# A change to a kernel

A Trainium2 kernel in raw Bass. Each change is traced through the code before it is run; then its result is given, and at the end why.

## The inputs

From the reference program:

~~~python
D_MODEL = 1024
BATCH = 1
SEQ = 256
DEPTH = 2
DEC_BATCH = 8
DEC_SEQ = 1
PAST_LEN = 256
PAGE_SIZE = 128
N_META = 16
N_EVEN = (DEPTH + 1) // 2
N_ODD = DEPTH // 2
D_SSM = D_MODEL // 2
SSM_GROUP = 16
N_SSM_GROUPS = D_SSM // SSM_GROUP
SSM_STATE = 64
N_HEADS = 8
HEAD_DIM = 64
D_ATT = N_HEADS * HEAD_DIM
N_IDX_HEADS = 8
IDX_DIM = 64
TOPK_MAX = 256
QBLOCK = 64
ROPE_THETA = 10000.0
POOL_WINDOWS = (2, 4, 8, 16)
POOL_GROUP_DIM = D_MODEL // len(POOL_WINDOWS)
POOL_HIST = max(POOL_WINDOWS) - 1
D_FF = 2816
N_EXPERTS = 8
TOP_K_EXPERTS = 2
D_FF_EXPERT = 3584
EPS = 1e-6
SPLITS = (D_SSM, D_SSM + D_ATT, D_SSM + 2 * D_ATT, D_SSM + 3 * D_ATT,
          D_SSM + 3 * D_ATT + N_IDX_HEADS * IDX_DIM,
          D_SSM + 3 * D_ATT + N_IDX_HEADS * IDX_DIM + IDX_DIM)
D_IN0 = SPLITS[-1] + N_IDX_HEADS
kernel_name = "hybrid_s5_dsa_pool_moe_step"
~~~

The reference program's inputs, by name, type and shape:

~~~text
x_prompt: float32 [1, 256, 1024]
x_sample: float32 [8, 1, 1024]
cache_k: float32 [1, 20, 128, 8, 64]
cache_v: float32 [1, 20, 128, 8, 64]
cache_kidx: float32 [1, 20, 128, 64]
page_table: int32 [8, 2]
state_ssm_re: float32 [1, 8, 32, 64]
state_ssm_im: float32 [1, 8, 32, 64]
state_pool: float32 [1, 8, 15, 1024]
meta_tokens: float32 [16, 1024]
norm_mix0: float32 [1, 1024]
w_in0: float32 [1, 1024, 2632]
q_norm: float32 [1, 64]
k_norm: float32 [1, 64]
ssm_lambda_re: float32 [1, 32, 64]
ssm_lambda_im: float32 [1, 32, 64]
ssm_log_dt: float32 [1, 32]
ssm_b_re: float32 [1, 32, 64, 16]
ssm_b_im: float32 [1, 32, 64, 16]
ssm_c_re: float32 [1, 32, 16, 64]
ssm_c_im: float32 [1, 32, 16, 64]
ssm_d: float32 [1, 512]
ssm_w_glu: float32 [1, 512, 512]
w_out0: float32 [1, 1024, 1024]
norm_ffn0: float32 [1, 1024]
ffn_w_gate: float32 [1, 1024, 2816]
ffn_w_up: float32 [1, 1024, 2816]
ffn_w_down: float32 [1, 2816, 1024]
norm_mix1: float32 [1, 1024]
pool_w: float32 [1, 4, 256, 256]
pool_scale: float32 [1, 1024]
norm_ffn1: float32 [1, 1024]
router_w: float32 [1, 1024, 8]
moe_w_gate: float32 [1, 8, 1024, 3584]
moe_w_up: float32 [1, 8, 1024, 3584]
moe_w_down: float32 [1, 8, 3584, 1024]
~~~

## The kernel

This version passes the check below. Parts that the changes do not touch are left out, as marked.

~~~python
import math
from contextlib import ExitStack
import numpy as np
import concourse.bass as bass
from concourse import mybir
F32 = mybir.dt.float32
I32 = mybir.dt.int32
U32 = mybir.dt.uint32
F32R = mybir.dt.float32r
ALU = mybir.AluOpType
ACT = mybir.ActivationFunctionType
AX = mybir.AxisListType
P = 128
D = 1024
C = D // P
NP_ = 272
NB = 8
T = NP_ + NB
TC = 3
TCN = [128, 128, 24]
QN = [128, 128, 16]
KN = [128, 256, 272]
H = 8
# ... lines 24 to 29 left out
FE = 3584
NE = 8
FC = FE // 512
# ... lines 33 to 39 left out
MAGIC = 12582912.0
WINDOWS = (2, 4, 8, 16)
NORM_AT = 1
# ... lines 43 to 49 stand in the diff
              ("c", NJ * 2 * 32)]
def offsets(cols):
    at, out = 0, {}
# ... lines 53 to 58 left out
PARAM_AT, PARAM_N = offsets(PARAM_COLS)
def shape_constants():
    c = np.zeros((P, CONST_N), np.float32)
    def put(name):
        a, n = CONST_AT[name]
        return c[:, a:a + n]
# ... lines 65 to 78 left out
    for tc in range(TC):
        t = tc * P + p
        init = np.where(np.arange(NP_)[None, :] <= t[:, None], 0.0, NEG)
        if tc == 2:
# ... lines 83 to 88 stand in the diff
        put("d8")[:, b * NB + b] = 1.0
        for half in range(2):
# ... lines 91 to 96 stand in the diff
MIXER_UNITS = ["u", "qi", "kw", "q", "k", "v", "glu", "wout0", "wout1"]
DENSE_UNITS = [f"ffn{i}" for i in range(FT // 2)] + [f"down{i}" for i in range(C)] + ["pool"]
UNITS = MIXER_UNITS + DENSE_UNITS
# ... lines 100 to 105 left out
def slot_before(n):
    earlier = [m for m in range(n) if slot_of(m) == slot_of(n)]
# ... lines 108 to 169 left out
def bank_uses(name):
    if name in SAMPLE_FILLS:
        return SAMPLE_FILLS.index(name) + 1
# ... lines 173 to 185 stand in the diff
PASSES_EXTRA = 4
PASSES = NE + PASSES_EXTRA
BLOCK = 1024
# ... lines 189 to 201 left out
PASS_BLOCKS = [(kind, j, q) for kind, j in PASS_UNITS for q in range(4)]
NBLK = len(PASS_BLOCKS)
PASS_BLOCK_AT = {b: n for n, b in enumerate(PASS_BLOCKS)}
# ... lines 205 to 212 stand in the diff
    with ExitStack() as ctx:
        sems = {}
        def sem(name):
            if name not in sems:
                sems[name] = ctx.enter_context(nc.semaphore(name))
            return sems[name]
        def sb(name, n, dt=F32):
            return ctx.enter_context(nc.sbuf_tensor(name, [P, n], dt))
        consts = sb("consts", CONST_KEPT)
        M2 = 14100
        small = sb("small", 1300)
        small_i = sb("small_i", 64, I32)
        expo = sb("expo", NJ, I32)
        with ExitStack() as early:
            low, params, xT, hT, ring = [early.enter_context(nc.sbuf_tensor(name, [P, n], F32)) for name, n in (
                ("low", M2), ("params", PARAM_N), ("xT", C * T), ("hT", C * T), ("ring", RING * SLOT))]
        WX_AT = PARAM_N - C * T
        UT_AT = SLOTS * SLOT + 2 * NJ * NP_ + 10 * NP_ + 2 * T + NB * 2 * HD + NB * 64 + T
        with ExitStack() as outs:
            qsr = outs.enter_context(nc.sbuf_tensor("qsr", [P, 2 * 512 + 32], F32R))
            outs.enter_context(nc.sbuf_tensor("under_wx", [P, M2 + WX_AT - 2 * 512 - 32], F32))
            wxr = outs.enter_context(nc.sbuf_tensor("wxr", [P, C * T], F32R))
            outs.enter_context(nc.sbuf_tensor("under_al", [P, PARAM_N - WX_AT + 4 * T], F32))
            alr = outs.enter_context(nc.sbuf_tensor("alr", [P, 4 * T], F32R))
            outs.enter_context(nc.sbuf_tensor("under_ul", [P, UT_AT], F32))
# ... lines 238 to 247 stand in the diff
        ybr = sb("ybr", 2 * D, F32R)
        sb("under_hT", PARAM_N + 2 * C * T - 2 * C * P - 2 * 2 * 512 - 2 * D)
        raw_w = sb("raw_w", PLACES * 2 * BLOCK)
        split = sb("split", PLACES * 2 * BLOCK, F32R)
        bank = [ctx.enter_context(nc.psum_tensor(f"bank{b}", [P, 512], F32)) for b in range(8)]
        bank_full = [sem(f"bank{b}_full") for b in range(8)]
        bank_free = [sem(f"bank{b}_free") for b in range(8)]
        slot_full = [sem(f"slot{s}_full") for s in range(SLOTS + 1)]
        def const(name):
            at, n = CONST_AT[name]
            return consts[:, at:at + n]
# ... lines 259 to 261 left out
        def carve(tensor, start):
            at = [start]
            def take(n):
                v = tensor[:, at[0]:at[0] + n]
                at[0] += n
                return v
# ... lines 268 to 277 left out
        tk, _ = carve(small, 0)
# ... lines 279 to 290 left out
        cur = tk(6)
        f16 = [tk(NJ) for _ in range(14)]
        tk, at = carve(low, 0)
# ... lines 294 to 325 left out
        tk, at = carve(ring, m1)
# ... lines 327 to 332 left out
        rope_c, rope_s = tabs[:, 0:T], tabs[:, T:2 * T]
        kin = tk(NB * 2 * HD).rearrange("p (b g d) -> p b g d", b=NB, g=2)
        qibd = tk(NB * 64)
# ... lines 336 to 341 left out
        tk, at = carve(ring, m1)
# ... lines 343 to 360 left out
        after = SLOT * RING - PLACES * 2 * BLOCK + FF_PLACES * 2 * BLOCK
# ... lines 362 to 364 left out
        tk, at = carve(low, 2 * FT * T)
# ... lines 366 to 368 left out
        tk, at = carve(low, 0)
# ... lines 370 to 372 left out
        tk, at = carve(low, FT * T + C * T + 6 * T)
# ... lines 374 to 381 left out
        hn4 = hnr[:, :].rearrange("p (r t d) -> p r t d", r=2, t=TC)
        pick = pickr[:, :].rearrange("p (t s) -> p t s", t=TC)
        yb3 = ybr[:, :].rearrange("p (r d) -> p r d", r=2)
        tk, at = carve(late, 0)
        acc = tk(TC * D).rearrange("p (t d) -> p t d", t=TC)
# ... lines 387 to 397 left out
        xrow = tk(D)
        sel, gate, slot_v, rk = [tk(TC * NE).rearrange("p (t e) -> p t e", t=TC) for _ in range(4)]
        pslot = tk((PASSES + 1) * TC).rearrange("p (i t) -> p i t", i=PASSES + 1)
        pgate = tk((PASSES + 1) * TC).rearrange("p (i t) -> p i t", i=PASSES + 1)
        pexp = tk(PASSES)
        cand = tk(TC * 16).rearrange("p (t b e) -> p t b e", t=TC, b=2)
        gcand = tk(TC * 16).rearrange("p (t b e) -> p t b e", t=TC, b=2)
        over, ranko = tk(16), tk(16)
# ... lines 406 to 411 stand in the diff
        g12 = tk(4 * TC).rearrange("p (k t) -> p k t", k=4)
# ... lines 413 to 418 stand in the diff
            eng.wait_ge(bank_free[bank_of(name)], bank_uses(name))
        def pass_filled(eng, name, i):
            b = PASS_BANK[name]
            eng.wait_ge(bank_full[b], FIRST_FILL[b] + len(PASS_FILLS[b]) * i + PASS_FILL_AT[name] + 1)
        def pass_emptied(eng, name, i):
            b = PASS_BANK[name]
            eng.wait_ge(bank_free[b], FIRST_FILL[b] + len(PASS_FILLS[b]) * i + PASS_FILL_AT[name] + 1)
        def past_filled(eng, name, i):
            b = PASS_BANK[name]
            assert PASS_FILL_AT[name] == len(PASS_FILLS[b]) - 1
            eng.wait_ge(bank_full[b], FIRST_FILL[b] + len(PASS_FILLS[b]) * i)
        def past_emptied(eng, name, i):
            b = PASS_BANK[name]
            assert PASS_FILL_AT[name] == len(PASS_FILLS[b]) - 1
            eng.wait_ge(bank_free[b], FIRST_FILL[b] + len(PASS_FILLS[b]) * i)
# ... lines 434 to 456 left out
        def _(sp):
            def to_slot(n, dst, src):
                sp.dma_start(dst, src).then_inc(slot_full[slot_of(n)], 16)
            def load_unit(n):
# ... lines 461 to 466 left out
                cols = {"u": 0, "q": 512, "k": 1024, "v": 1536, "qi": 2048}
# ... lines 468 to 489 left out
            sp.dma_start(pages[0:1, :], a["page_table"]).then_inc(sem("pages_in"), 16)
            sp.wait_ge(sem("x_in"), 16)
# ... lines 492 to 497 stand in the diff
                    for b in range(NB):
                        for g in range(2):
                            page = sp.value_load(pages[0:1, 2 * b + g:2 * b + g + 1], min_val=0, max_val=a["n_pool"] - 1)
# ... lines 501 to 508 left out
            sp.wait_ge(sem("rs_ready"), 2)
            sp.wait_ge(sem("last_state"), 1)
# ... lines 511 to 524 left out
            def expert_half(e, after, h):
                kind, j = PASS_UNITS[h // 2]
                k, s = h % 2, h % PLACES
                if kind == "down":
                    f = 4 * j + 2 * k
                    src = a["moe_down"].rearrange("e (f p) n -> p (e f) n", p=P)[:, bass.ds(e * (FE // P) + f, 2), :]
                else:
                    src = a["moe_" + kind][bass.ds(e, 1), k * 512:(k + 1) * 512, j * 512:(j + 1) * 512].rearrange(
# ... lines 533 to 553 left out
            sp.wait_ge(sem("count_ready"), 1)
# ... lines 555 to 571 left out
        def _(pool):
            done = [0]
            def link(ins):
                done[0] += 1
                ins.then_inc(sem("pool_step"), 1)
                pool.wait_ge(sem("pool_step"), done[0])
# ... lines 578 to 580 left out
            nc.gpsimd.memset(qibd, 0.0).then_inc(sem("zeroed"), 1)
# ... lines 582 to 651 left out
            for t in range(TC):
                pool.dma_start(o["kidx"][t * P:t * P + TCN[t], :], z3["kid"][0:TCN[t], t, :]).then_inc(sem("ki_out"), 16)
            filled(pool, ("y", 3))
            nc.gpsimd.memset(psbd, 0.0).then_inc(sem("probs_zeroed"), 1)
            for n in ("v", "k"):
                for t in range(TC):
                    name = (n if n == "v" else "kt", t)
                    emptied(pool, name)
                    pool.dma_start(o[n][t * P:t * P + TCN[t], :], z3[n][0:TCN[t], t, :]).then_inc(sem("kv_out"), 16)
            filled(pool, ("wout", C - 1))
            pool.dma_start(hist.rearrange("p c b r -> p (c b r)"), a["hist"]).then_inc(sem("hist_in"), 16)
            pool.wait_ge(sem("pooled"), len(WINDOWS))
            filled(pool, ("pool", C - 1))
# ... lines 665 to 670 stand in the diff
            def open_fill(name):
                if bank_uses(name) > 1:
                    pe.wait_ge(bank_free[bank_of(name)], bank_uses(name) - 1)
# ... lines 674 to 1074 left out
            def first_rows(half):
                b = PASS_BANK[("gather", half)]
                pe.wait_ge(bank_free[b], BEFORE_FILL[b])
# ... lines 1078 to 1080 left out
                last.then_inc(bank_full[b], 1)
            def first_turn(half):
                b = PASS_BANK[("gather", half)]
                pe.wait_ge(bank_free[b], BEFORE_FILL[b] + 1)
                for q in range(4):
# ... lines 1086 to 1091 stand in the diff
                    last = mm(bank[b][:, :], pickTr[:, t * P:(t + 1) * P], yb3[:, part, half * 512:(half + 1) * 512],
                              start=(part == 0), stop=(part == 1))
                last.then_inc(bank_full[b], 1)
# ... lines 1095 to 1097 left out
            pe.wait_ge(sem("pick_ready"), 1)
# ... lines 1099 to 1104 left out
            for half in range(2):
                b = PASS_BANK[("y", half)]
                pe.wait_ge(bank_free[b], BEFORE_FILL[b])
# ... lines 1108 to 1116 stand in the diff
                    return bank[b]
                def pfull(name):
                    return bank_full[PASS_BANK[name]]
                def split_mm(outs, n, xs):
# ... lines 1121 to 1123 left out
                    for hi, lo, out, cols, start, stop in xs:
# ... lines 1125 to 1130 left out
                        if stop:
                            last.then_inc(outs, 1) if not isinstance(outs, dict) else last.then_inc(outs[cols.start], 1)
# ... lines 1133 to 1142 left out
                def hidden_T(j):
                    out = open_pass(("hT", j))
                    pass_emptied(pe, ("up", j), i)
# ... lines 1146 to 1165 stand in the diff
                    last.then_inc(pfull(("gather", half)), 1)
                for half in range(2):
                    past_emptied(pe, ("gather", half), i)
                for kind, j in PASS_UNITS:
# ... lines 1170 to 1173 left out
                    for q in range(4):
                        if kind == "down":
                            down_block(j, q)
                        else:
                            split_mm(pfull((kind, j)), PASS_BLOCK_AT[(kind, j, q)],
                                     [(xg4[:, 0, c, :], xg4[:, 1, c, :], out[:, :], slice(512 * (c % 2), 512 * (c % 2) + 512),
# ... lines 1180 to 1210 stand in the diff
            A = nc.scalar.activation
            first = PARAM_AT["h0r"][0]
            act.dma_start(params[:, 0:first], a["params"][:, 0:first]).then_inc(sem("params_in"), 16)
# ... lines 1214 to 1220 left out
            def root(k):
                filled(act, f"norm{k}")
                A(std, ps(f"norm{k}")[:, 0:T], ACT.Sqrt, bias=eps, scale=1.0 / D).then_inc(free(f"norm{k}"), 1)
# ... lines 1224 to 1228 left out
            act.wait_ge(sem("zeroed"), 1)
# ... lines 1230 to 1488 left out
            A(g12[:, 1, :], g12[:, 0, :], ACT.Exp).then_inc(sem("router_exp"), 1)
# ... lines 1490 to 1494 left out
                        copy_out(("xn", t, i), acc[0:n, t, i * 512:(i + 1) * 512], ps(("xn", t, i))[0:n, :])
            token_copies((0, 1))
            for half in range(2):
                b = PASS_BANK[("gather", half)]
                act.wait_ge(bank_full[b], BEFORE_FILL[b] + 1)
                A(xrow[:, half * 512:(half + 1) * 512], bank[b][:, :], ACT.Copy).then_inc(bank_free[b], 1)
            for half in range(2):
                b = PASS_BANK[("gather", half)]
                act.wait_ge(bank_full[b], BEFORE_FILL[b] + 2)
# ... lines 1504 to 1528 stand in the diff
                    if kind == "gate" and q == 3:
                        if j >= 2:
                            pass_emptied(act, ("up", j - 2), i)
                        pass_filled(act, ("gate", j), i)
                        b = PASS_BANK[("gate", j)]
# ... lines 1534 to 1545 stand in the diff
                    if (kind, j, q) == ("down", FC - 2, 2):
                        hidden_high(FC - 1)
                if another:
                    for n in range(AHEAD):
                        high_part(i + 1, n)
            n_last = act.value_load(exp_i[0:1, PASSES + 1:PASSES + 2], min_val=NE - 1, max_val=PASSES - 1)
# ... lines 1552 to 1557 stand in the diff
                  ACT.Copy).then_inc(sem("high_copied"), 1)
        @block.vector
        def _(dve):
            TT, TS, STT = nc.vector.tensor_tensor, nc.vector.tensor_scalar, nc.vector.scalar_tensor_tensor
            done = [0]
            def link(ins):
                done[0] += 1
                ins.then_inc(sem("dve_step"), 1)
                dve.wait_ge(sem("dve_step"), done[0])
            def norm(k, g):
                emptied(dve, f"norm{k}")
                link(nc.vector.reciprocal(rs, std))
                for c in range(C):
                    STT(h3[:, c, :], x3[:, c, :], g[:, c:c + 1], rs, ALU.mult, ALU.mult).then_inc(sem("normed"), 1)
# ... lines 1572 to 1673 left out
            for name in FILLS[FILL_NO[("qi", 0)]:FILL_NO[LOOP_END]]:
# ... lines 1675 to 1677 left out
                elif kind in ("qis", "qs", "ks"):
                    filled(dve, name)
                    TT(zs[:, name[1], :], ps(name)[:, 0:T], rope_s, ALU.mult).then_inc(free(name), 1)
                    if name == ("qis", 3):
                        rotate(qiT3, 0, name).then_inc(sem("qi_ready"), 1)
                        dve.wait_ge(sem("qi_ready"), 1)
                        dve.wait_ge(sem("zeroed"), 1)
                        for hh in range(2):
# ... lines 1686 to 1691 stand in the diff
                        link(rotate(qT3, 1, name))
                        root_inverse("qn", 0)
# ... lines 1694 to 1696 left out
                elif kind == "kis":
                    filled(dve, name)
                    TT(zs[0:HD, 0, :], ps(name)[0:HD, 0:T], rope_s[0:HD, :], ALU.mult).then_inc(free(name), 1)
# ... lines 1700 to 1709 left out
                elif kind in ("qe", "ke"):
                    dst = qT3 if kind == "qe" else kT3
# ... lines 1712 to 1872 left out
                TT(ffa[:, f % 2, :], ps(("gate", f))[:, 0:T], rs, ALU.mult).then_inc(free(("gate", f)), 1)
# ... lines 1874 to 1877 left out
                TT(ffa[:, 2 + f % 2, :], ps(("up", f))[:, 0:T], rs, ALU.mult).then_inc(free(("up", f)), 1)
# ... lines 1879 to 1950 left out
            TT(sel, sel, const("valid")[:, 0:TC].unsqueeze(2).to_broadcast([P, TC, NE]), ALU.mult).then_inc(sem("picked"), 1)
            dve.wait_ge(sem("picked"), 1)
            dve.wait_ge(sem("hn_zeroed"), 1)
            for t in range(TC):
                for i in range(2):
                    n, cols = TCN[t], slice(i * 512, (i + 1) * 512)
                    dve.wait_ge(sem("hn_high"), 2 * t + i + 1)
                    low_rows = hn4[0:n, 1, t, cols] if t < 2 else hn4[LOW_ROWS:LOW_ROWS + n, 0, t, cols]
                    STT(low_rows, ps(("h2n", t, i))[0:n, :], token_rs[0:n, t:t + 1], hn4[0:n, 0, t, cols].bitcast(F32),
                        ALU.mult, ALU.subtract).then_inc(free(("h2n", t, i)), 1)
# ... lines 1961 to 1963 left out
            link(TS(slot_v, slot_v, -1.0, None, ALU.add))
            link(nc.vector.tensor_copy(slot_v[LOW_ROWS:LOW_ROWS + 24, 2, :], slot_v[0:24, 2, :]))
# ... lines 1966 to 1971 stand in the diff
            nc.vector.tensor_tensor_scan(ranko, ones[:, 0:16], over, 0.0, ALU.mult, ALU.add).then_inc(free("rank"), 1)
            emptied(dve, "rank")
            TS(exp_i[:, PASSES:PASSES + 1], ranko[:, 15:16], float(NE), None, ALU.add)
            TS(exp_i[:, PASSES + 1:PASSES + 2], ranko[:, 15:16], float(NE - 1), None, ALU.add).then_inc(sem("count_ready"), 1)
# ... lines 1976 to 1982 left out
            def gathered_low(half):
                cs = slice(4 * half, 4 * half + 4)
                dve.wait_ge(sem("high_copied"), half + 1)
                TT(xg4[:, 1, cs, :], bank[PASS_BANK[("gather", half)]][:, :].rearrange("p (c s) -> p c s", c=4),
                   xg4[:, 0, cs, :].bitcast(F32), ALU.subtract).then_inc(bank_free[PASS_BANK[("gather", half)]], 1)
            for k in range(4):
# ... lines 1989 to 1995 stand in the diff
                for t in range(TC):
                    sv_ = src[:, t, :, :].rearrange("p b e -> p (b e)").unsqueeze(1).to_broadcast([P, 4, 16])
# ... lines 1998 to 2009 stand in the diff
            nc.vector.tensor_copy(exp_i[:, 0:PASSES], pexp).then_inc(sem("passes_ready"), 1)
            dve.wait_ge(sem("passes_ready"), 1)
            def add_scattered(k, b):
                t, half = k // 2, k % 2
                n = TCN[t]
                dst = acc[0:n, t, half * 512:(half + 1) * 512]
# ... lines 2016 to 2048 stand in the diff
                    if kind == "gate" and q == 3 and j > 0:
                        hidden_low(j - 1)
                    if kind == "up" and q == 3:
                        pass_emptied(dve, ("gate", j), i)
                        pass_filled(dve, ("up", j), i)
                        if j >= 2:
# ... lines 2055 to 2087 stand in the diff
    def per_channel(v):
        return v.reshape(-1, P).T
    x = np.concatenate([i["meta_tokens"], i["x_prompt"][0], i["x_sample"][:, 0]], axis=0)
    p = np.zeros((P, PARAM_N), f)
    def put(name, v):
        at, n = PARAM_AT[name]
        p[:, at:at + n] = v.reshape(-1, n)
# ... lines 2095 to 2148 left out
~~~

## The check

Each version is built for the chip and then run in the instruction-level simulator with its race detector on. The run must end, and the outputs must be finite and agree with the reference within bounds. A version can fail by a data race, a semaphore race, a deadlock, NaN or inf, wrong values, a read of memory that it has not written, or a refusal by the build. The simulator fills memory that was never written with NaN and refuses most reads of bytes that still belong to an earlier tile.

## Change 1, to the kernel above

~~~diff
--- before.py
+++ after.py
@@ -43,7 +43,7 @@
 GELU_C = math.sqrt(2.0 / math.pi)
 CONST_COLS = [("ident", 128), ("ones", 128), ("tri", 128), ("iota", 128), ("swap", 128), ("hsel", 14),
               ("init", 816), ("rsel", 64), ("m24", 24), ("d8", 64), ("rw", 64), ("valid", 4),
-              ("ecol", 16), ("hmask", H), ("bsel", NB), ("rope_c", T), ("rope_s", T)]
+              ("ecol", 16), ("tok", 2 * TC + 1), ("hmask", H), ("bsel", NB), ("rope_c", T), ("rope_s", T)]
 PARAM_COLS = [("g_mix0", C), ("g_ffn0", C), ("g_mix1", C), ("g_ffn1", C), ("pool_scale", C),
               ("d_skip", 4), ("lam_re", NJ), ("lam_im", NJ), ("log_dt", NJ), ("qg", HD), ("kg", HD),
               ("router", C * NE), ("h0r", NJ * NB), ("h0i", NJ * NB), ("b", 4 * 2 * 128),
@@ -83,6 +83,8 @@
             init[32:40] = np.where(np.arange(NP_)[None, :] < SK, 0.0, NEG)
         put("init")[:, tc * NP_:(tc + 1) * NP_] = init
         put("valid")[:, tc] = t < T
+        put("tok")[:, tc] = np.where(t < T, t, 0)
+        put("tok")[:, TC + tc] = np.where(t < T, t - 2 * T, 0)
     for b in range(NB):
         put("rsel")[32 + b, b * H:(b + 1) * H] = 1.0
         put("m24")[b * H:(b + 1) * H, 16 + b] = 1.0
@@ -91,6 +93,7 @@
             put("bsel")[HD * half + b * H:HD * half + (b + 1) * H, b] = 1.0
     for g, w in enumerate(WINDOWS):
         put("rw")[:, g * 16:g * 16 + w - 1] = w * (1.0 / np.arange(1, w, dtype=np.float32))
+    put("tok")[:, 2 * TC] = 2 * T + p
     put("hmask")[:] = (p[:, None] % H == np.arange(H)[None, :])
     put("ecol")[:] = np.tile(np.arange(NE), 2)[None, :]
     return c
@@ -173,13 +176,15 @@
     return FILL_NO[name] // BANKS + 1
 PASS_FILLS = [[("gate", j) for j in range(0, FC, 2)], [("up", j) for j in range(0, FC, 2)],
               [("gate", j) for j in range(1, FC, 2)] + [("gather", 1)], [("up", j) for j in range(1, FC, 2)],
-              [("scatter", 1), ("scatter", 3), ("hT", 0), ("scatter", 5)] + [("hT", j) for j in range(1, FC)],
-              [("y", 0)], [("y", 1)],
-              [("scatter", k) for k in (0, 2, 4)] + ["pickT", ("rows", 0), ("rows", 1), ("gather", 0)]]
+              [("hT", j) for j in range(FC)], [("y", 0)], [("y", 1)], ["slots", ("gather", 0)]]
+LAST_FILLS = [len(names) for names in PASS_FILLS]
+LAST_FILLS[2] -= 1
+LAST_FILLS[7] = 1
 PASS_BANK = {name: b for b, names in enumerate(PASS_FILLS) for name in names}
 PASS_FILL_AT = {name: k for names in PASS_FILLS for k, name in enumerate(names)}
 BEFORE_FILL = [sum(bank_of(n) == b for n in FILLS) for b in range(BANKS)] + [len(SAMPLE_FILLS)]
-AHEAD_FILLS = {PASS_BANK[name]: k for name, k in ((("gather", 0), 2), (("gather", 1), 2), (("y", 0), 1), (("y", 1), 1))}
+AHEAD_FILLS = {PASS_BANK[name]: k for name, k in ((("gather", 0), 2), (("gather", 1), 2), (("y", 0), 1), (("y", 1), 1),
+                                                   (("hT", 0), 1))}
 FIRST_FILL = [n + AHEAD_FILLS.get(b, 0) for b, n in enumerate(BEFORE_FILL)]
 GATHER_PARTS = [(0, 0), (0, 1), (1, 0), (1, 1), (2, 0)]
 LOW_ROWS = 32
@@ -205,8 +210,8 @@
 PASS_HALVES = NBLK // 2
 RAW_USES = PASS_HALVES // PLACES
 FIRST_HIGH, FIRST_LOW = 3, 4
-HIGH_ORDER = ([("y", 0), ("y", 1)] + [("hT", j) for j in range(FC - 1)] + [("gather", 0), ("gather", 1)]
-              + [("hT", FC - 1)])
+HIGH_ORDER = [("hT", j) for j in range(FC - 1)] + [("gather", 0), ("gather", 1), ("hT", FC - 1)]
+LAST_HIGHS = [("hT", j) for j in range(FC)]
 LAST_BANKS = (7, 4, 0, 1, 2, 3)
 HIGH_AT = {name: k for k, name in enumerate(HIGH_ORDER)}
 def hybrid_step(nc, a, o):
@@ -238,10 +243,14 @@
             ulr = outs.enter_context(nc.sbuf_tensor("ulr", [P, 4 * T], F32R))
         with ExitStack() as middle:
             hffr = middle.enter_context(nc.sbuf_tensor("hffr", [P, 2 * FT * T], F32R))
+        LATE_N = M2 - 2 * TC * D - 2 * TC * P
+        with ExitStack() as moved:
+            rows_sum = moved.enter_context(nc.sbuf_tensor("rows_sum", [P, 2 * TC * D], F32))
+            moved.enter_context(nc.sbuf_tensor("under_y_row", [P, 2 * TC * P + LATE_N + 2 * C * P + 2 * 2 * 512], F32))
+            y_row = moved.enter_context(nc.sbuf_tensor("y_row", [P, D], F32))
         hnr = sb("hnr", 2 * TC * D, F32R)
         pickr = sb("pickr", TC * P, F32R)
         pickTr = sb("pickTr", TC * P, F32R)
-        LATE_N = M2 - 2 * TC * D - 2 * TC * P
         late = sb("late", LATE_N)
         xgr = sb("xgr", 2 * C * P, F32R)
         hbr = sb("hbr", 2 * 2 * 512, F32R)
@@ -406,6 +415,10 @@
         oh = tk(4 * 16).rearrange("p (k e) -> p k e", k=4)
         prod = tk(TC * 4 * 16).rearrange("p (t k e) -> p t k e", t=TC, k=4)
         idxf = tk(TC * 8).rearrange("p (t e) -> p t e", t=TC)
+        pdst = tk(PASSES * TC).rearrange("p (i t) -> p i t", i=PASSES)
+        dstv = tk(TC * NE).rearrange("p (t e) -> p t e", t=TC)
+        dcand = tk(TC * 16).rearrange("p (t b e) -> p t b e", t=TC, b=2)
+        dcur = tk(2 * TC).rearrange("p (t k) -> p t k", t=TC)
         oh1, oh2 = [tk(TC * NE).rearrange("p (t e) -> p t e", t=TC) for _ in range(2)]
         lgt = tk(TC * NE).rearrange("p (t e) -> p t e", t=TC)
         m8r = tk(TC * 8).rearrange("p (t e) -> p t e", t=TC)
@@ -413,6 +426,10 @@
         assert at[0] <= LATE_N, at
         exp_i, idx_u = small_i[:, 0:PASSES + 2], small_i[:, 16:40].bitcast(U32)
         pages = small_i[:, 48:64]
+        slots_now, slots_kept = small_i[:, 40:42], small_i[:, 42:43]
+        hn_rows = nc.dram_tensor("hn_rows", (T, D), F32).ap()
+        y_rows = nc.dram_tensor("y_rows", (2 * T + P, D), F32).ap()
+        rows4 = rows_sum[:, :].rearrange("p (r t d) -> p r t d", r=2, t=TC)
         def filled(eng, name):
             eng.wait_ge(bank_full[bank_of(name)], bank_uses(name))
         def emptied(eng, name):
@@ -492,6 +509,11 @@
             sp.wait_ge(sem("consts_in"), 16)
             for n in range(len(MIXER_UNITS) - 1):
                 load_unit(n)
+                if n == 3:
+                    sp.wait_ge(sem("zeroed"), 1)
+                    for h in range(2):
+                        sp.dma_start(y_rows[0:5 * P, h * 512:(h + 1) * 512].rearrange("(b p) n -> p b n", p=P),
+                                     qibd.unsqueeze(1).to_broadcast([P, 5, 512])).then_inc(sem("y_rows_zeroed"), 16)
                 if n == 2:
                     sp.dma_start(tabs, a["consts"][:, CONST_KEPT:]).then_inc(sem("tables_in"), 16)
                     sp.wait_ge(sem("pages_in"), 16)
@@ -665,6 +687,57 @@
             nc.gpsimd.memset(hn4[:, :, 2, :].bitcast(F32), 0.0).then_inc(sem("hn_zeroed"), 1)
             emptied(pool, "norm3")
             nc.gpsimd.memset(pickTr[:, :].bitcast(F32), 0.0).then_inc(sem("late_zeros"), 1)
+            for half in range(2):
+                b = PASS_BANK[("gather", half)]
+                pool.wait_ge(bank_full[b], BEFORE_FILL[b] + 1)
+            parts = hn4.bitcast(F32)
+            link(nc.gpsimd.tensor_copy(rows4[0:24, 1, 2, :], parts[LOW_ROWS:LOW_ROWS + 24, 0, 2, :]))
+            for t in range(TC):
+                remainder = parts[:, 1, t, :] if t < 2 else rows4[0:24, 1, 2, :]
+                last = TT(rows4[0:TCN[t], 0, t, :], parts[0:TCN[t], 0, t, :], remainder, ALU.add)
+            last.then_inc(sem("rows_summed"), 1)
+            pool.wait_ge(sem("rows_summed"), 1)
+            for t in range(TC):
+                pool.dma_start(hn_rows[t * P:t * P + TCN[t], :], rows4[0:TCN[t], 0, t, :]).then_inc(sem("hn_out"), 16)
+            pool.wait_ge(sem("pages_in"), 16)
+            def wait_count(s, n):
+                pool.wait_ge(s, n)
+                pool.sem_inc(sem("pool_passed"))
+            nc.gpsimd.tensor_copy(slots_kept, const("tok")[:, 2 * TC:2 * TC + 1]).then_inc(sem("slots_moved"), 1)
+            pool.wait_ge(sem("slots_moved"), 1)
+            pool.wait_ge(sem("y_rows_zeroed"), 32)
+            pool.wait_ge(bank_free[PASS_BANK[("hT", 0)]], BEFORE_FILL[PASS_BANK[("hT", 0)]] + 1)
+            pool.wait_ge(sem("hn_out"), 16 * TC)
+            pool.wait_ge(sem("count_ready"), 1)
+            n_pass = pool.value_load(exp_i[0:1, PASSES:PASSES + 1], min_val=NE, max_val=PASSES)
+            n_last = pool.value_load(exp_i[0:1, PASSES + 1:PASSES + 2], min_val=NE - 1, max_val=PASSES - 1)
+            def scatter_rows(i):
+                for half in range(2):
+                    past_emptied(pool, ("y", half), i)
+                pool.sem_inc(sem("pool_passed"))
+                pool.indirect_dma_start(
+                    out=y_rows, out_offset=bass.IndirectOffsetOnAxis(ap=slots_kept.bitcast(U32), axis=0), in_=y_row[:, :],
+                    in_offset=None, bounds_check=2 * T + P - 1).then_inc(sem("y_out"), 16)
+            with pool.Fori(0, n_last) as i:
+                scatter_rows(i)
+                wait_count(sem("y_out"), 16 * i + 16)
+                nc.gpsimd.tensor_copy(slots_kept, slots_now[:, 1:2]).then_inc(sem("slots_moved"), 1)
+                wait_count(sem("slots_moved"), i + 2)
+                pass_emptied(pool, "slots", i)
+                for half in range(2):
+                    past_filled(pool, ("gather", half), i)
+                pool.sem_inc(sem("pool_passed"))
+                pool.indirect_dma_start(
+                    out=xrow, out_offset=None, in_=hn_rows,
+                    in_offset=bass.IndirectOffsetOnAxis(ap=slots_now[:, 0:1].bitcast(U32), axis=0),
+                    bounds_check=T - 1).then_inc(sem("rows_in"), 16)
+                wait_count(sem("rows_in"), 16 * i + 16)
+            scatter_rows(n_last)
+            wait_count(sem("y_out"), 16 * n_pass)
+            for k in range(2):
+                for t in range(TC):
+                    pool.dma_start(rows4[0:TCN[t], k, t, :], y_rows[k * T + t * P:k * T + t * P + TCN[t], :]
+                                   ).then_inc(sem("earlier_rows"), 16)
         @block.tensor
         def _(pe):
             mm = nc.tensor.matmul
@@ -1086,6 +1159,10 @@
                     cols = slice((4 * half + q) * P, (4 * half + q + 1) * P)
                     last = nc.tensor.transpose(bank[b][:, q * P:(q + 1) * P], xrow[:, cols], ident)
                 last.then_inc(bank_full[b], 1)
+            def slot_numbers(out):
+                for t in range(TC):
+                    last = mm(out[:, 0:2], pick[:, t, :].bitcast(F32), dcur[:, t, :], start=(t == 0), stop=(t == TC - 1))
+                return last
             def scatter_half(k, b):
                 t, half = k // 2, k % 2
                 for part in range(2):
@@ -1108,9 +1185,14 @@
                 for k in range(2):
                     last = mm(bank[b][:, k * 256:(k + 1) * 256], pickTr[:, 0:P], pickTr[:, 0:256], start=True, stop=True)
                 last.then_inc(bank_full[b], 1)
+            b = PASS_BANK[("hT", 0)]
+            pe.wait_ge(bank_free[b], BEFORE_FILL[b])
+            pe.wait_ge(sem("places_ready"), 1)
+            slot_numbers(bank[b]).then_inc(bank_full[b], 1)
             pe.wait_ge(sem("count_ready"), 1)
             n_pass = pe.value_load(exp_i[0:1, PASSES:PASSES + 1], min_val=NE, max_val=PASSES)
-            with pe.Fori(0, n_pass) as i:
+            n_last = pe.value_load(exp_i[0:1, PASSES + 1:PASSES + 2], min_val=NE - 1, max_val=PASSES - 1)
+            def one_pass(i, another):
                 def open_pass(name):
                     b = PASS_BANK[name]
                     pe.wait_ge(bank_free[b], FIRST_FILL[b] + len(PASS_FILLS[b]) * i + PASS_FILL_AT[name])
@@ -1146,20 +1228,9 @@
                     for f in range(4):
                         last = nc.tensor.transpose(out[:, f * P:(f + 1) * P], hb[:, j % 2, f * P:(f + 1) * P], ident)
                     last.then_inc(pfull(("hT", j)), 1)
-                def scatter_pair(t):
-                    for half in range(2):
-                        past_emptied(pe, ("y", half), i)
-                        open_pass(("scatter", 2 * t + half))
-                        scatter_half(2 * t + half, PASS_BANK[("scatter", 2 * t + half)])
-                def gather_rows(half):
-                    out = open_pass(("rows", half))
-                    for t, part in GATHER_PARTS:
-                        last = mm(out[:, :], pick[:, t, :], hn4[:, part, t, half * 512:(half + 1) * 512],
-                                  start=(t == 0 and part == 0), stop=(t == TC - 1))
-                    last.then_inc(pfull(("rows", half)), 1)
                 def turn_rows(half):
                     out = open_pass(("gather", half))
-                    pass_emptied(pe, ("rows", half), i)
+                    pe.wait_ge(sem("rows_in"), 16 * i + 16)
                     for q in range(4):
                         cols = slice((4 * half + q) * P, (4 * half + q + 1) * P)
                         last = nc.tensor.transpose(out[:, q * P:(q + 1) * P], xrow[:, cols], ident)
@@ -1180,31 +1251,27 @@
                                        c == 0, c == C - 1) for c in (2 * q, 2 * q + 1)])
                         if (kind, j, q) == ("down", FC - 2, 1):
                             hidden_T(FC - 1)
-                    if kind == "gate" and j == 0:
-                        scatter_pair(0)
-                    elif kind == "gate":
+                    if kind == "gate" and j:
                         hidden_T(j - 1)
-                    elif (kind, j) == ("up", 0):
-                        scatter_pair(1)
-                    elif (kind, j) == ("up", 1):
-                        scatter_pair(2)
-                    elif (kind, j) == ("down", 0):
-                        out = open_pass("pickT")
+                    elif (kind, j) == ("down", 2) and another:
+                        out = open_pass("slots")
+                        pe.wait_ge(sem("pick_ready"), i + 2)
+                        slot_numbers(out).then_inc(pfull("slots"), 1)
+                    elif (kind, j) == ("down", 2):
+                        out = open_pass("slots")
                         for t in range(TC):
                             last = nc.tensor.transpose(out[:, t * P:(t + 1) * P], pick[:, t, :].bitcast(F32), ident)
-                        last.then_inc(pfull("pickT"), 1)
-                    elif (kind, j) == ("up", FC - 1):
+                        last.then_inc(pfull("slots"), 1)
+                    elif (kind, j) == ("up", FC - 1) and another:
                         for half in range(2):
                             turn_rows(half)
-                    if (kind, j) == ("up", FC - 2):
-                        pe.wait_ge(sem("pick_ready"), i + 2)
-                        gather_rows(0)
-                    elif (kind, j) == ("gate", FC - 1):
-                        gather_rows(1)
+            with pe.Fori(0, n_last) as i:
+                one_pass(i, True)
+            one_pass(n_last, False)
             for half in range(2):
                 past_emptied(pe, ("y", half), n_pass)
             for k, b in enumerate(LAST_BANKS):
-                pe.wait_ge(bank_free[b], FIRST_FILL[b] + len(PASS_FILLS[b]) * n_pass)
+                pe.wait_ge(bank_free[b], FIRST_FILL[b] + len(PASS_FILLS[b]) * n_last + LAST_FILLS[b])
                 scatter_half(k, b)
         @block.scalar
         def _(act):
@@ -1504,25 +1571,26 @@
                 A(xg4[:, 0, 4 * half:4 * half + 4, :], bank[b][:, :].rearrange("p (c s) -> p c s", c=4),
                   ACT.Copy).then_inc(sem("high_copied"), 1)
             token_copies((2,))
+            def take_slots(numbers):
+                A(slots_now[:, 0:1], numbers[:, 0:1], ACT.Copy)
+                return A(slots_now[:, 1:2], numbers[:, 1:2], ACT.Identity, bias=const("tok")[:, 2 * TC:2 * TC + 1])
+            b = PASS_BANK[("hT", 0)]
+            act.wait_ge(bank_full[b], BEFORE_FILL[b] + 1)
+            take_slots(bank[b]).then_inc(bank_free[b], 1)
             act.wait_ge(sem("count_ready"), 1)
             n_pass = act.value_load(exp_i[0:1, PASSES:PASSES + 1], min_val=NE, max_val=PASSES)
             def one_pass(i, another):
-                def take(name, dst, src):
-                    pass_filled(act, name, i)
-                    A(dst, src, ACT.Copy).then_inc(bank_free[PASS_BANK[name]], 1)
                 def high_copy(name, dst, src):
                     pass_filled(act, name, i)
                     A(dst, src, ACT.Copy).then_inc(sem("high_copied"), 1)
                 def hidden_high(j):
                     high_copy(("hT", j), hb5[:, j % 2, 0, :, :],
                               bank[PASS_BANK[("hT", 0)]][:, :].rearrange("p (f s) -> p f s", f=4))
-                def y_high(half):
-                    A(yb3[:, 0, half * 512:(half + 1) * 512], bank[PASS_BANK[("y", half)]][:, :],
-                      ACT.Copy).then_inc(sem("high_copied"), 1)
+                act.wait_ge(sem("slots_moved"), i + 1)
                 for half in range(2):
                     past_filled(act, ("y", half), i)
-                for half in range(2):
-                    y_high(half)
+                    b = PASS_BANK[("y", half)]
+                    A(y_row[:, half * 512:(half + 1) * 512], bank[b][:, :], ACT.Copy).then_inc(bank_free[b], 1)
                 for n, (kind, j, q) in enumerate(PASS_BLOCKS):
                     if n + AHEAD < NBLK:
                         high_part(i, n + AHEAD)
@@ -1534,12 +1602,15 @@
                         A(th[:, j % 2, :], bank[b][:, :], ACT.Silu).then_inc(bank_free[b], 1)
                         if j > 0:
                             hidden_high(j - 1)
-                    if (kind, j, q) == ("down", 0, 3):
-                        take("pickT", pickTr[:, :], bank[PASS_BANK["pickT"]][:, 0:TC * P])
-                    if (kind, j, q) in (("gate", FC - 1, 0), ("up", FC - 1, 0)):
-                        half = int(kind == "up")
-                        take(("rows", half), xrow[:, half * 512:(half + 1) * 512], bank[PASS_BANK[("rows", half)]][:, :])
-                    if (kind, j, q) == ("down", FC - 2, 0):
+                    if (kind, j, q) == ("gate", 4, 0):
+                        pass_filled(act, "slots", i)
+                        b = PASS_BANK["slots"]
+                        if another:
+                            act.wait_ge(sem("slots_moved"), i + 2)
+                            take_slots(bank[b]).then_inc(bank_free[b], 1)
+                        else:
+                            A(pickTr[:, :], bank[b][:, 0:TC * P], ACT.Copy).then_inc(bank_free[b], 1)
+                    if (kind, j, q) == ("down", FC - 2, 0) and another:
                         for half in range(2):
                             high_copy(("gather", half), xg4[:, 0, 4 * half:4 * half + 4, :],
                                       bank[PASS_BANK[("gather", half)]][:, :].rearrange("p (c s) -> p c s", c=4))
@@ -1552,6 +1623,7 @@
             with act.Fori(0, n_last) as i:
                 one_pass(i, True)
             one_pass(n_last, False)
+            act.wait_ge(sem("y_out"), 16 * n_pass)
             for half in range(2):
                 past_filled(act, ("y", half), n_pass)
                 A(yb3[:, 0, half * 512:(half + 1) * 512], bank[PASS_BANK[("y", half)]][:, :],
@@ -1686,6 +1758,7 @@
                             half = slice(HD * hh, HD * hh + HD)
                             for c in range(4):
                                 at = 2 * c + hh
+                                dve.wait_ge(sem("y_rows_zeroed"), 32)
                                 last = nc.vector.tensor_copy(qibd[0:HD, at:at + 72 * (NB - 1) + 1:72], qiT3[half, c, NP_:T])
                         last.then_inc(sem("sample_index_q"), 1)
                     elif name == ("qs", 3):
@@ -1966,6 +2039,11 @@
             for t in range(TC):
                 last = TS(pick[:, t, :], iota, slot_v[:, t, 0:1], None, ALU.is_equal)
             last.then_inc(sem("pick_ready"), 1)
+            link(STT(dstv, oh2, float(T), const("tok")[:, TC:2 * TC].unsqueeze(2).to_broadcast([P, TC, NE]), ALU.mult, ALU.add))
+            link(TT(dstv, dstv, slot_v, ALU.subtract))
+            link(nc.vector.memset(dstv[LOW_ROWS:2 * LOW_ROWS, 2, :], 0.0))
+            nc.vector.tensor_copy(dcur[:, :, 0:1], const("tok")[:, 0:TC].unsqueeze(2))
+            nc.vector.tensor_copy(dcur[:, :, 1:2], dstv[:, :, 0:1]).then_inc(sem("places_ready"), 1)
             ov2 = over.rearrange("p (b e) -> p b e", b=2)
             for b in range(2):
                 link(TS(ov2[:, b, :], rp[:, TC, :], 128.0 * (b + 1), None, ALU.is_gt))
@@ -1989,7 +2067,6 @@
                 link(STT(oh[:, k, :], ranko, float(k + 1), over, ALU.is_equal, ALU.mult))
             for b in range(2):
                 link(TS(cand[:, :, b, :], slot_v, -128.0 * (b + 1), None, ALU.add))
-                link(nc.vector.tensor_copy(gcand[:, :, b, :], gate))
             nc.vector.memset(pgate[:, 0:1, :], 0.0)
             nc.vector.memset(pslot[:, PASSES:PASSES + 1, :], -1.0)
             def pass_table(dst, src, first):
@@ -1998,12 +2075,15 @@
                     link(TT(prod[:, t, :, :], sv_, oh, ALU.mult))
                 link(nc.vector.tensor_reduce(dst[:, NE:PASSES, :].rearrange("p i t -> p t i"), prod, AX.X, ALU.add))
                 link(nc.vector.tensor_copy(dst[:, 0:NE, :].rearrange("p e t -> p t e"), first))
-            pass_table(pslot[:, 0:PASSES, :], cand, slot_v)
             gathered_low(0)
             gathered_low(1)
             for n in range(FIRST_LOW, AHEAD):
                 low_part(0, n)
-            pass_table(pgate[:, 1:PASSES + 1, :], gcand, gate)
+            pass_table(pslot[:, 0:PASSES, :], cand, slot_v)
+            for b in range(2):
+                link(TS(dcand[:, :, b, :], dstv, 128.0 * (b + 1), None, ALU.add))
+            pass_table(pdst, dcand, dstv)
+            link(nc.vector.memset(pdst[LOW_ROWS:2 * LOW_ROWS, :, 2:3], 0.0))
             link(TT(prod[:, 0, :, :], const("ecol").unsqueeze(1).to_broadcast([P, 4, 16]), oh, ALU.mult))
             link(nc.vector.tensor_copy(pexp[:, 0:NE], iota[:, 0:NE]))
             link(nc.vector.tensor_reduce(pexp[:, NE:PASSES], prod[:, 0, :, :], AX.X, ALU.add))
@@ -2016,33 +2096,32 @@
                 return STT(dst, bank[b][0:n, :], cur[0:n, TC + t:TC + t + 1], dst, ALU.mult, ALU.add)
             def one_pass(i, another):
                 def low_copy(name, dst, src, high):
-                    dve.wait_ge(sem("high_copied"), len(HIGH_ORDER) * i + (2 + HIGH_AT[name] + 1))
+                    at = HIGH_AT[name] if another else LAST_HIGHS.index(name)
+                    dve.wait_ge(sem("high_copied"), len(HIGH_ORDER) * i + (2 + at + 1))
                     TT(dst, src, high.bitcast(F32), ALU.subtract).then_inc(bank_free[PASS_BANK[name]], 1)
                 def hidden_low(j):
                     low_copy(("hT", j), hb5[:, j % 2, 1, :, :],
                              bank[PASS_BANK[("hT", 0)]][:, :].rearrange("p (f s) -> p f s", f=4), hb5[:, j % 2, 0, :, :])
-                def add_pair(t):
-                    for half in range(2):
-                        pass_filled(dve, ("scatter", 2 * t + half), i)
-                        b = PASS_BANK[("scatter", 2 * t + half)]
-                        add_scattered(2 * t + half, b).then_inc(bank_free[b], 1)
-                for half in range(2):
-                    cols = slice(half * 512, (half + 1) * 512)
-                    low_copy(("y", half), yb3[:, 1, cols], bank[PASS_BANK[("y", half)]][:, :], yb3[:, 0, cols])
-                nc.vector.tensor_copy(cur[:, 0:TC].unsqueeze(1), pslot[:, bass.ds(i + 1, 1), :])
-                nc.vector.tensor_copy(cur[:, TC:2 * TC].unsqueeze(1), pgate[:, bass.ds(i, 1), :]).then_inc(sem("pass_cols"), 1)
-                dve.wait_ge(sem("pass_cols"), i + 1)
+                def add_earlier(k, t):
+                    n = TCN[t]
+                    return STT(acc[0:n, t, :], rows4[0:n, k, t, :], g12[0:n, 2 + k, t:t + 1], acc[0:n, t, :], ALU.mult, ALU.add)
+                earlier = {("gate", 2, 0): (0, 0), ("up", 2, 0): (1, 0), ("down", 1, 0): (0, 1), ("gate", 3, 0): (1, 1),
+                           ("up", 3, 0): (0, 2), ("down", 2, 0): (1, 2)}
                 for n, (kind, j, q) in enumerate(PASS_BLOCKS):
                     if n + AHEAD < NBLK:
                         low_part(i, n + AHEAD)
-                    if (kind, j, q) == ("up", 0, 0):
-                        add_pair(0)
-                    if (kind, j, q) == ("gate", 1, 0):
-                        add_pair(1)
-                    if (kind, j, q) == ("down", 0, 0):
-                        add_pair(2)
-                    if (kind, j, q) == ("gate", 3, 0):
-                        pass_filled(dve, "pickT", i)
+                    if (kind, j, q) in earlier and not another:
+                        k, t = earlier[(kind, j, q)]
+                        dve.wait_ge(sem("earlier_rows"), 16 * 2 * TC)
+                        if k:
+                            dve.wait_ge(sem("earlier_added"), 2 * t + 1)
+                        add_earlier(k, t).then_inc(sem("earlier_added"), 1)
+                    if (kind, j, q) == ("gate", 3, 0) and another:
+                        pass_filled(dve, ("hT", 0), i)
+                        nc.vector.tensor_copy(dcur[:, :, 1:2], pdst[:, bass.ds(i + 1, 1), :].rearrange("p i t -> p t i"))
+                        nc.vector.tensor_copy(cur[:, 0:TC].unsqueeze(1), pslot[:, bass.ds(i + 1, 1), :]
+                                              ).then_inc(sem("pass_cols"), 1)
+                        dve.wait_ge(sem("pass_cols"), i + 1)
                         for t in range(TC):
                             last = TS(pick[:, t, :], iota, cur[:, t:t + 1], None, ALU.is_equal)
                         last.then_inc(sem("pick_ready"), 1)
@@ -2055,33 +2134,38 @@
                             pass_filled(dve, ("hT", j - 2), i)
                         b = PASS_BANK[("up", j)]
                         TT(hb[:, j % 2, :], th[:, j % 2, :], bank[b][:, :], ALU.mult).then_inc(bank_free[b], 1)
-                    if (kind, j, q) == ("down", FC - 2, 0):
+                    if (kind, j, q) == ("down", FC - 2, 0) and another:
                         for half in range(2):
                             cs = slice(4 * half, 4 * half + 4)
                             low_copy(("gather", half), xg4[:, 1, cs, :],
                                      bank[PASS_BANK[("gather", half)]][:, :].rearrange("p (c s) -> p c s", c=4), xg4[:, 0, cs, :])
                     if (kind, j, q) == ("down", FC - 2, 2):
                         hidden_low(FC - 1)
-                for k in (2 * TC - 2, 2 * TC - 1):
-                    pass_emptied(dve, ("scatter", k), i)
                 if another:
                     for n in range(AHEAD):
                         low_part(i + 1, n)
+            for t in range(TC):
+                for i in range(2):
+                    emptied(dve, ("xn", t, i))
             dve.wait_ge(sem("count_ready"), 1)
             n_pass = dve.value_load(exp_i[0:1, PASSES:PASSES + 1], min_val=NE, max_val=PASSES)
             n_last = dve.value_load(exp_i[0:1, PASSES + 1:PASSES + 2], min_val=NE - 1, max_val=PASSES - 1)
             with dve.Fori(0, n_last) as i:
                 one_pass(i, True)
             one_pass(n_last, False)
+            for b in range(2):
+                link(nc.vector.tensor_copy(gcand[:, :, b, :], gate))
+            pass_table(pgate[:, 1:PASSES + 1, :], gcand, gate)
+            dve.wait_ge(sem("earlier_added"), 2 * TC)
             for half in range(2):
                 cols = slice(half * 512, (half + 1) * 512)
-                dve.wait_ge(sem("high_copied"), len(HIGH_ORDER) * n_pass + (2 + half + 1))
+                dve.wait_ge(sem("high_copied"), len(HIGH_ORDER) * n_last + (2 + len(LAST_HIGHS) + half + 1))
                 TT(yb3[:, 1, cols], bank[PASS_BANK[("y", half)]][:, :], yb3[:, 0, cols].bitcast(F32),
                    ALU.subtract).then_inc(bank_free[PASS_BANK[("y", half)]], 1)
             nc.vector.tensor_copy(cur[:, TC:2 * TC].unsqueeze(1), pgate[:, bass.ds(n_pass, 1), :]).then_inc(sem("pass_cols"), 1)
-            dve.wait_ge(sem("pass_cols"), n_pass + 1)
+            dve.wait_ge(sem("pass_cols"), n_pass)
             for k, b in enumerate(LAST_BANKS):
-                dve.wait_ge(bank_full[b], FIRST_FILL[b] + len(PASS_FILLS[b]) * n_pass + 1)
+                dve.wait_ge(bank_full[b], FIRST_FILL[b] + len(PASS_FILLS[b]) * n_last + (LAST_FILLS[b] + 1))
                 add_scattered(k, b).then_inc(sem("rows_done"), 1)
 def pack_inputs(i):
     f = np.float32
~~~

### Trace

1. The hunks in order.
 - `CONST_COLS` gains `tok`, 7 columns, filled in `shape_constants`.
 - `PASS_FILLS` is rebuilt: bank 4 holds hT only, bank 7 holds `slots` and gather 0. `LAST_FILLS` is new, `AHEAD_FILLS` gains hT, and `HIGH_ORDER` drops y. `LAST_HIGHS` is new.
 - `rows_sum` and `y_row` are overlaid; `pdst, dstv, dcand, dcur` join `late`; `slots_now, slots_kept` and DRAM `hn_rows, y_rows` appear.
 - SP zeroes `y_rows` from `qibd`.
 - Pool sums hn rows, stores them, and loops over indirect scatter and gather.
 - PE drops the scatters and row gathers inside the passes, adds `slot_numbers`, and peels the last pass.
 - ACT copies y to `y_row` and takes slots.
 - DVE waits before writing `qibd`, builds `dstv` and `pdst`, adds earlier rows in the last pass, and moves the gate table to the end.

2. Overlays. `rows_sum` is 2*3*1024 = 6144 floats, the size of `hnr` at the same start. `y_row` follows 6144 + 768 + LATE_N + 2048 + 2048. The final layout is hnr 6144, pickr and pickTr 768, late, xgr 2048, hbr 2048, then ybr. So `y_row` is exactly `yb3[:, 0]`.
 `late` grows by 36+24+48+6 = 114 floats against LATE_N = 7188. The lines that would give its total are left out, and so is what `low` still holds under the shifted tail. SBUF growth is 28 bytes for `tok`; the total cannot be formed.
 `small_i`: exp_i 0:14, idx 16:40, slots 40:43, pages 48:64 are disjoint.

3. Index arithmetic. For a token in slot s, `dstv` = T*oh2 + t - 2T - s. The one-hot matmul puts that in row s, and the bias 2T+p with p = s gives T*oh2 + t. An empty slot gives 2T+p, at most 687, inside the 688 rows. The gather index of an empty slot is 0.
 Are rows 32..55 of tile 2, which duplicate the slots, counted twice? `tok` is 0 there because t >= 280, and `memset(dstv[LOW_ROWS:2 * LOW_ROWS, 2, :], 0.0)` clears the destination. `pdst` gets the same memset. Overflow: dcand adds 128(b+1) while the slot falls by the same amount, so the sum holds. `pick` is viewed as F32, as `dcur` is.

4. Zeroing. 5*128 = 640 rows cover the 560 rows read at the end. Two DMAs give 32; DVE waits for 32 before it writes `qibd`, and Pool waits for 32 before the first scatter. SP waits for `zeroed`, which comes from Pool's own early memset, so no cycle forms there.

5. The hn sum works in place on `hnr`. Could PE still be reading? Pool waits for `bank_full[b]` at BEFORE+1 on both gather banks, incremented by the last matmul of `first_rows`. The copy from partitions 32..55 to 0..23 crosses 16-partition groups, but `link` waits before the add. All adds are followed by a wait on `rows_summed`, and the three stores by `hn_out` 48. The definition of `TT` in the Pool block would lie in left-out lines.

6. Bank 4. The initial `slot_numbers` is fill BEFORE+1, freed by ACT; FIRST_FILL = BEFORE+1. hT 0 of pass 0 waits for free >= FIRST, so ACT's read is over. Bank 7: FIRST = BEFORE+2. In pass i, slots opens at FIRST+2i and ACT frees it; gather 0 opens at FIRST+2i+1 and DVE frees it. With n_last = 7 the last pass holds only slots, and the final wait is FIRST+14+1. Bank 2: three odd gates, so LAST_FILLS is 3. These agree.

7. y. The initial fill is BEFORE+1. ACT in pass i waits for full >= FIRST+i, copies, and frees to BEFORE+1+i. Pool's `past_emptied(pool, ("y", half), i)` wants FIRST+i, the same value. After n_pass copies plus DVE's final one, free is BEFORE+1+n_pass, which PE's final wait wants.
 Can ACT overwrite `y_row` while scatter i reads it? Pass i+1 waits for `slots_moved` >= i+2, incremented after `y_out` reaches 16i+16. The final `yb3[:, 0]` write waits for 16*n_pass; there are n_last+1 scatters, so that count is reached with all landed.

8. Slots. Pass 0: `slots_kept` = 2T+p, so the zero y goes to the dump rows. Then kept takes the pass 0 destinations, slots_moved = 2, and ACT at gate 4 may overwrite `slots_now`. Pool waits for the slots bank freed (FIRST+2i+1) before the gather reads column 0. A middle trip, i = 3: moved 5, y_out 64, rows_in 64. The next copy of column 1 follows `rows_in`, and ACT's next write follows `slots_moved` again.

9. `xrow`. The gather DMA waits for `past_filled` on both gather banks, whose last transposes read the old rows; the asserts hold (index 1 of 2, 3 of 4). PE's `turn_rows` waits for `rows_in` 16i+16. It stands at up 6, after gate 4 has released slots. PE, ACT, Pool, PE run forward without a cycle.

10. `dcur` and `pick`. DVE at gate 3 waits for hT 0 of pass i, which PE issues after the previous `slot_numbers`; matmuls complete in program order. `pick_ready` i+2 comes from the last compare, behind the `dcur` copy on DVE's FIFO. In the last pass `pick` stays and is transposed to `pickTr`; final scatters wait for bank 7's free count.

11. high_copied. Each looping pass makes 6+2+1 = 9, matching `len(HIGH_ORDER)`; the last makes 7. The final half 0 wait is 9*n_last + 2 + 7 + 1. pass_cols: n_last in the loop plus one gives n_pass, the value waited for.

12. Earlier rows. Pool loads them after `y_out` 16*n_pass; `hnr` has no reader left. DVE waits for 96. The second add per tile waits for 2t+1: 1, 3, 5. The scattered adds wait for 6. `acc` is complete through `emptied(dve, ("xn", t, i))`. Rows a token gets only in the last pass read zero in `y_rows` and arrive through `pickTr` with `pgate[n_pass]`. That g12 rows 2 and 3 are the weights for oh1 and oh2 rests on left-out lines, as does oh2 being finite in padding rows.

13. The riskiest new access is the indirect scatter reading `y_row` and `slots_kept` while ACT runs ahead; `act.wait_ge(sem("slots_moved"), i + 1)` after the `y_out` wait closes it. No fault follows from the printed lines. What remains is the `late` assert, aliasing under the shifted tail, and builder rules for the new Pool instructions. The forecast is a pass.

Verdict before the run: it passes the check (chance of passing: 73 in 100).

### Result

The version passed the check. It also gave the right result on a Trainium2 chip.

## Why change 1 passed

A near version read memory that it had not written, or went out of bounds:

~~~text
RuntimeError: Attempt to read data for sbuf tensor rows_sum (id: 23) accessed memory that's potentially conflicting with
  - hnr (line 225, 
~~~

From that version to this one:

~~~diff
--- before.py
+++ after.py
@@ -691,7 +691,9 @@
                 b = PASS_BANK[("gather", half)]
                 pool.wait_ge(bank_full[b], BEFORE_FILL[b] + 1)
-            link(nc.gpsimd.tensor_copy(rows4[0:24, 1, 2, :], rows4[LOW_ROWS:LOW_ROWS + 24, 0, 2, :]))
+            parts = hn4.bitcast(F32)
+            link(nc.gpsimd.tensor_copy(rows4[0:24, 1, 2, :], parts[LOW_ROWS:LOW_ROWS + 24, 0, 2, :]))
             for t in range(TC):
-                last = TT(rows4[0:TCN[t], 0, t, :], rows4[0:TCN[t], 0, t, :], rows4[0:TCN[t], 1, t, :], ALU.add)
+                remainder = parts[:, 1, t, :] if t < 2 else rows4[0:24, 1, 2, :]
+                last = TT(rows4[0:TCN[t], 0, t, :], parts[0:TCN[t], 0, t, :], remainder, ALU.add)
             last.then_inc(sem("rows_summed"), 1)
             pool.wait_ge(sem("rows_summed"), 1)
~~~

The place most easily broken is Pool's in-place sum over bytes that carry two names: `rows_sum` and `hnr` start at the same address and are both 6144 floats. The bytes of `hn4` were last written as `hnr`, so their first read must go through `hnr` too.

`parts = hn4.bitcast(F32)` does this. The copy reads `parts[LOW_ROWS:LOW_ROWS + 24, 0, 2, :]`, the adds read `parts`, and results are written through `rows4`. The one operand read through `rows4`, `rows4[0:24, 1, 2, :]` for t = 2, was written through `rows4` by the linked copy just before. No add reads through `parts` what an earlier add has written: each t has its own columns.

The near version read the same addresses as `rows4[LOW_ROWS:LOW_ROWS + 24, 0, 2, :]` and `rows4[0:TCN[t], 0, t, :]`. The message refuses a read of `rows_sum` that conflicts with `hnr`, likely at the copy, its first such read. The deciding rule is the check's refusal of bytes that still belong to an earlier tile, and the message shows it applied. Addresses and waits are the same in both forms, so the line satisfies the checker. The near version on a chip was not run.

The order itself is kept by `pool.wait_ge(bank_full[b], BEFORE_FILL[b] + 1)` on both gather banks.

The trace in hindsight. The pass was forecast, but the risk that the near version shows was not closed. Step 5 saw that the sum "works in place on `hnr`" and checked only order: PE's reads, the copy across partitions, the stores. It never asked under which name the bytes are read. Step 2 worked out the overlay correctly: 6144 floats each, 114 more floats in `late`, 7188 for `LATE_N`. Step 13 named the indirect scatter as riskiest; its ordering does hold.

Steps 2, 5 and 12 rested on left-out lines: the `late` total, Pool's `TT`, and the `g12` weights and `oh2` padding. Step 9 also leans on the unprinted order of `PASS_UNITS`. The pass settles, for this input, the assert, the aliasing and the acceptance of the new Pool instructions.

To carry over. When a change lays a new SBUF tensor over a live one and works in place, check for each operand that it is read under the name through which those bytes were last written, besides checking the waits.
